# A change to a kernel

A Trainium2 kernel in raw Bass. Each change is traced through the code before it is run; then its result is given, and at the end why.

## The inputs

From the reference program:

~~~python
D_MODEL = 1024
BATCH = 1
SEQ = 256
DEPTH = 2
N_HEADS = 16
N_KV_GROUPS = 2
HEADS_PER_GROUP = N_HEADS // N_KV_GROUPS
HEAD_DIM = 64
N_KV_PARTS = 6
N_BRANCH = 3
L_CMP = 32
STRIDE_CMP = 16
L_SLC = 64
N_SEL = 16
WINDOW = 512
Q_CHUNK = 64
CONV_WIDTH = 31
FFN_HIDDEN = -(-(8 * D_MODEL) // (3 * 256)) * 256
EPS = 1e-6
NEG = -1e30
FORCE = 1e9
DEPTH_2 = 1
N_MEM = 256
D_MIX = D_MODEL
ML_HEADS = 4
ML_DH = D_MIX // 2 // ML_HEADS
ML_W = ML_HEADS * ML_DH
ML_CHUNK = 64
CONV_W = 4
FX_HEADS = 8
FX_DH = (D_MIX - ML_W) // FX_HEADS
FX_W = FX_HEADS * FX_DH
Q_BLOCK = 128
X_HEADS = 4
X_DH = D_MODEL // X_HEADS
D_FF = 4 * D_MODEL
IN_SIZES = (2 * ML_W, ML_W, ML_W, ML_HEADS, ML_HEADS, FX_W, FX_W, FX_W, FX_HEADS)
IN_COLS = 4 * ML_W + 2 * ML_HEADS + 3 * FX_W + FX_HEADS
_drawn_inputs = setup_inputs
def setup_inputs(seed=0):
    out = dict(first_inputs(seed))
    for name, value in second_inputs(seed + 1).items():
        if name != "x":
            out[name + "_2"] = value
    return out
def setup_inputs(seed=0):
    import zlib
    import numpy as np
    out = dict(_drawn_inputs(seed))
    spreads = {}
    factors = {'a_ln_b': 3.12,
     'cmp_pos_k': 8.0,
     'b_norm': 4.921,
     'ml_conv_b_2': 8.0,
     'ml_b_i_2': 64.0,
     'ml_b_f_2': 34.936,
     'fx_b_f_2': 26.168,
     'ln_x_2': 5.077,
     'ln_mem_2': 3.583}
    for name, (base, spread) in spreads.items():
        noise = np.random.default_rng([zlib.crc32(name.encode()), seed]).standard_normal(out[name].shape)
        drawn = base * np.exp(spread * noise) if base else spread * noise
        out[name] = __import__('jax').numpy.asarray(drawn.astype(out[name].dtype))
    for name, factor in factors.items():
        out[name] = (out[name] * factor).astype(out[name].dtype)
    return out
~~~

## The kernel

This version passes the check below. Parts that the changes do not touch are left out, as marked.

~~~python
from contextlib import ExitStack
import concourse.bass as bass
from concourse import mybir
F32 = mybir.dt.float32
F32R = mybir.dt.float32r
ACT = mybir.ActivationFunctionType
ALU = mybir.AluOpType
AX = mybir.AxisListType
P = 128
S, D = 256, 1024
TT = S // P
KT = D // P
EPS = 1e-6
NEG = -1e30
TAPS, TAPS2 = 31, 4
# ... lines 16 to 18 left out
HEADS, GROUPS, DH = 16, 2, 64
NCMP = 15
MLH, MLD = 4, 128
FXH = 8
XH = 4
# ... lines 24 to 26 left out
TAPG = 8
# ... lines 28 to 32 left out
CONV, FFN0, NSA, FFN1, MID, IN2, MEM, CROSS, FF, LAST = range(10)
def build_kernel(nc, a, out):
    col, n = {}, 0
    for name, rows in VECS:
        col[name] = n
# ... lines 38 to 40 left out
    with ctx:
        def sb(name, shape, dt=F32):
# ... lines 43 to 45 left out
        def sem(name):
            return ctx.enter_context(nc.semaphore(name))
# ... lines 48 to 54 left out
        actf = act[:, :]
        PAD = TAPS - 1
        u = sb("u", [P, KT, PAD + S])
        v = sb("v", [P, KT, S])
        vf = v[:, :, :].rearrange("p a b -> p (a b)")
        qT = sb("qT", [P, KT, S])
        qTf = qT[:, :, :].rearrange("p a b -> p (a b)")
        gain_row = sb("gain_row", [P, D])
        gain_ml = sb("gain_ml", [P, MLH * MLD])
        ident = sb("ident", [P, P])
        ones = sb("ones", [P, P])
        mean_w = sb("mean_w", [P, P])
        vecT = sb("vecT", [P, P])
        tapT = sb("tapT", [P, KT, TAPS + TAPS2])
# ... lines 69 to 73 left out
        nhalf = sb("nhalf", [P, 8])
        posT = sb("posT", [P, 2, 32])
        soft = sb("soft", [P, 2, 800])
        softf = soft[:, :, :].rearrange("p a b -> p (a b)")
        pt = sb("pt", [P, 2, 1024])
        ptf = pt[:, :, :].rearrange("p a b -> p (a b)")
        ssq = sb("ssq", [P, 20])
        msq = sb("msq", [P, 20])
        root_diag = sb("root_diag", [P, TT, P])
        rstd = sb("rstd", [P, 20])
        gates = sb("gates", [P, TT, 48])
        phi2 = sb("phi2", [P, 2, DH])
# ... lines 86 to 94 left out
        gate_bias = sb("gate_bias", [FXH, 3])
        gtok = sb("gtok", [P, TT, 16])
        bank = [ctx.enter_context(nc.psum_tensor(f"bank{i}", [P, 512], F32)) for i in range(8)]
        vecs = ptf[:, 0:P]
# ... lines 99 to 105 stand in the diff
        BIAS = 416
        biases = actf[:, 0:HEADS * BIAS].rearrange("p (h c) -> p h c", c=BIAS)
        k2 = vf[:, 0:1024].rearrange("p (g b k) -> p g b k", g=GROUPS, b=2)
        vtok = vf[:, 1024:1536].rearrange("p (t b c) -> p t b c", t=TT, b=2)
# ... lines 110 to 120 left out
        NSA_PIECES = [slice(256, 271), slice(0, 128), slice(128, 256),
                      slice(272, 287), slice(288, 544), slice(544, 800)]
        raw_loaded = [sem(f"raw_loaded{i}") for i in range(RAWS)]
        split_hi = sem("split_hi")
        split_lo = sem("split_lo")
# ... lines 126 to 131 stand in the diff
        gains_loaded = sem("gains_loaded")
# ... lines 133 to 136 left out
        conv_link = sem("conv_link")
        conv_dve = sem("conv_dve")
        silu_hi = sem("silu_hi")
        silu_lo = sem("silu_lo")
# ... lines 141 to 143 left out
        pool_step = sem("pool_step")
        consts_built = sem("consts_built")
        bias_built = sem("bias_built")
        h_ready = sem("h_ready")
        ss_ready = sem("ss_ready")
        ms_ready = sem("ms_ready")
        rstd_ready = sem("rstd_ready")
# ... lines 151 to 155 left out
        pre_turned = sem("pre_turned")
        pre_copied = sem("pre_copied")
        up_done = sem("up_done")
        gate_act = sem("gate_act")
        glu_done = sem("glu_done")
        diag_built = sem("diag_built")
        diag_used = sem("diag_used")
        conv_out = sem("conv_out")
# ... lines 164 to 169 stand in the diff
        silu_ready = sem("silu_ready")
        pads_zero = sem("pads_zero")
# ... lines 172 to 211 left out
        chunks, chunk_of, freed, is_split, used_cols = [], {}, [], [], []
# ... lines 213 to 222 left out
        def wide(stage, w, start, width, by=None):
# ... lines 224 to 294 left out
            def through(c):
                while at[0] <= min(c, len(chunks) - 1):
                    if is_split[at[0]]:
                        emit(at[0], nth[at[0]])
                    at[0] += 1
# ... lines 300 to 319 left out
            return [(t, c) for c in range(2) for t in range(TT)]
# ... lines 321 to 338 stand in the diff
                sp.dma_start(h[:, t, :], a["x"][0].rearrange("(t p) n -> p t n", p=P)[:, t, :]
                             ).then_inc(x_loaded[t], 16)
            for c, parts in enumerate(chunks):
                if c >= RAWS:
                    last = c - RAWS
                    if is_split[last]:
                        sp.wait_ge(split_lo, nth[last] + 1)
                    else:
# ... lines 347 to 352 stand in the diff
                             scaled[:, t, :]).then_inc(out_stored, 16)
# ... lines 354 to 363 stand in the diff
            nc.gpsimd.memset(valid[:, :], 1.0).then_inc(pool_step, 1)
            nc.gpsimd.memset(ones[:, :], 1.0).then_inc(pool_step, 1)
            nc.gpsimd.iota(dist8[:, 0:P], pattern=[[8, P]], base=0, channel_multiplier=-8,
                           allow_small_or_imprecise_dtypes=True).then_inc(pool_step, 1)
            nc.gpsimd.iota(dist8[:, P:3 * P], pattern=[[8, 2 * P]], base=-8 * P, channel_multiplier=-8,
                           allow_small_or_imprecise_dtypes=True).then_inc(pool_step, 1)
# ... lines 370 to 377 stand in the diff
            for m in (dist8, causal):
# ... lines 379 to 381 left out
            mask(causalT[:, 0:2 * P], [[1, 2 * P]], 0, -1)
# ... lines 383 to 399 stand in the diff
                slope = 2.0 ** (-8.0 * (i + 1) / HEADS)
# ... lines 401 to 407 left out
            nc.gpsimd.tensor_scalar(den[:, 4, :], den[:, 3, :], 1.0 / MLD, EPS, ALU.mult,
                                    ALU.add).then_inc(ml_ms, 1)
            pool.wait_ge(ml_ms, 1)
            nc.gpsimd.tensor_tensor(den[:, 5, :], den[:, 4, :], nhalf[:, :], ALU.pow).then_inc(ml_rstd, 1)
            for k in (CROSS, FF, LAST):
                root(k)
        @block.scalar
# ... lines 415 to 430 stand in the diff
                    sc.wait_ge(*freed[of_split[m - SPLITS]])
# ... lines 432 to 435 left out
            def squares(k, src, ready, between=None):
                idx = turning.index(k) if k in turning else None
                def diagonal(t):
                    if idx:
                        sc.wait_ge(turned, 4 * idx)
                    sc.wait_ge(rstd_ready, TT * k + t + 1)
                    nc.scalar.activation(root_diag[:, t, :], ident[:, :], ACT.Copy,
                                         scale=rstd[:, TT * k + t:TT * k + t + 1]).then_inc(root_diag_ready, 1)
                for t in range(TT):
                    ready(t)
                    nc.scalar.activation(scaled[:, t, :], src[:, t, :], ACT.Square, scale=D ** -0.5,
                                         accum_out=ssq[:, TT * k + t:TT * k + t + 1]).then_inc(ss_ready, 1)
# ... lines 448 to 468 left out
            sc.wait_ge(consts_built, 1)
            squares(CONV, h, lambda t: sc.wait_ge(x_loaded[t], 16))
# ... lines 471 to 483 stand in the diff
            for ft in range(KT):
# ... lines 485 to 487 left out
                    sc.wait_ge(glu_done, ft - 3)
# ... lines 489 to 505 stand in the diff
                                     ACT.Square).then_inc(squared, 1)
# ... lines 507 to 513 stand in the diff
                                     ).then_inc(silu_ready, 1)
            def ffn_act(which):
                stage = f"ffn{which}"
                for ft in range(FT):
# ... lines 518 to 520 left out
                    nc.scalar.activation(softf[:, b], bank[ft % 4][:, 0:S], ACT.Silu).then_inc(gate_act, 1)
# ... lines 522 to 534 left out
            for half in range(2):
                nc.scalar.activation(k2[DH * half:DH * half + DH, 1, :, :].rearrange("p b k -> p (b k)"),
                                     bank[5][DH:P, :], ACT.Copy).then_inc(kv_act, 1)
# ... lines 538 to 553 left out
            def nsa_exp(i):
                s = soft[:, i % 2, :]
                sc.wait_ge(shifted, i + 1)
                for n, piece in enumerate(NSA_PIECES):
                    x = nc.scalar.activation(s[:, piece], s[:, piece], ACT.Exp, scale=-1.0,
                                             bias=nmax[:, i % 2, n:n + 1], accum_out=rsum[:, i % 2, n:n + 1])
                x.then_inc(exp_done, 1)
            def nsa_evac(i):
                sc.wait_ge(p_turned, i + 1)
                if i >= 2:
                    sc.wait_ge(pv_done, i - 1)
                nc.scalar.activation(pt[:, i % 2, 384:768], bank[5][:, 0:384], ACT.Copy)
                nc.scalar.activation(pt[0:NCMP, i % 2, 768 + P:1024], bank[5][0:NCMP, 384:512],
                                     ACT.Copy).then_inc(pt_act, 1)
            def out_hi(pv, dst, src):
# ... lines 569 to 579 stand in the diff
            sc.wait_ge(shifted, HEADS)
# ... lines 581 to 587 left out
            sc.dma_start(gain_row[:, :], a["ln_f_2"].rearrange("(a n) -> a n", a=1)
                         .broadcast_to([P, D])).then_inc(last_gain_loaded, 16)
# ... lines 590 to 627 left out
            for i in range(MLH):
# ... lines 629 to 631 left out
                nc.scalar.activation(w[:, S:3 * P], w[:, S:3 * P], ACT.Exp,
                                     bias=rcol[:, 1, i:i + 1]).then_inc(ml_exp, 1)
            sc.wait_ge(ml_copied, MLH + 1)
            nc.scalar.activation(mlsq, num[:, :, 0:MLD], ACT.Square).then_inc(act_link, 1)
            def fx_exp(i):
                n, s = HEADS + i, soft[:, i % 2, :]
                sc.wait_ge(shifted, n + 1)
                nc.scalar.activation(s[:, 0:P], s[:, 0:P], ACT.Exp, scale=-1.0, bias=nmax[:, i % 2, 0:1],
                                     accum_out=rsum[:, i % 2, 0:1])
                nc.scalar.activation(s[:, P:3 * P], s[:, P:3 * P], ACT.Exp, scale=-1.0,
                                     bias=nmax[:, i % 2, 1:2],
                                     accum_out=rsum[:, i % 2, 1:2]).then_inc(exp_done, 1)
            def fx_evac(i):
                n = HEADS + i
                sc.wait_ge(p_turned, n + 1)
                if i < 2:
                    sc.wait_ge(ml_num, MLH)
                else:
                    sc.wait_ge(pv_done, n - 1)
# ... lines 651 to 660 stand in the diff
            for t in range(TT):
                sc.wait_ge(ml_turned, t + 1)
                nc.scalar.activation(xn[0][:, 0:MLH, tok(t)], bank[4 + t][:, :].rearrange("p (h c) -> p h c", h=MLH),
# ... lines 664 to 671 left out
            def x_exp(i):
                n = HEADS + FXH + i
                sc.wait_ge(shifted, n + 1)
                for t in range(TT):
                    x = nc.scalar.activation(soft[:, i % 2, S * t:S * t + S], bank[4 + i % 2][:, S * t:S * t + S],
                                             ACT.Exp, scale=XSCALE, bias=nmax[:, i % 2, 2 + t:3 + t],
                                             accum_out=rsum[:, i % 2, t:t + 1])
                x.then_inc(exp_done, 1)
# ... lines 680 to 684 left out
                nc.scalar.activation(pt[:, i % 2, 0:512], bank[6 + i % 2][:, :], ACT.Copy).then_inc(pt_act, 1)
# ... lines 686 to 695 stand in the diff
            h_squares(FF)
# ... lines 697 to 710 left out
        def _(ve):
            links = [0]
            def link(x):
                links[0] += 1
                x.then_inc(dve_link, 1)
                ve.wait_ge(dve_link, links[0])
# ... lines 717 to 734 left out
            def add(k):
                last = last_before(k)
                through(last + 1)
                for n, (t, c) in enumerate(ends(k)):
                    ve.wait_ge(acc_done, 4 * residuals.index(k) + n + 1)
                    part = h[:, t, 512 * c:512 * c + 512]
                    x = nc.vector.tensor_tensor(part, part, bank[4 + 2 * t + c][:, :], ALU.add)
                    if c == 1:
                        x.then_inc(h_ready, 1)
            nc.vector.memset(gate_bias[:, :], 0.0).then_inc(pads_zero, 1)
# ... lines 745 to 756 stand in the diff
                through(chunk_of["pw1"][ft] + 2)
                ve.wait_ge(gate_act, ft + 1)
                b = col["a_pw1_b"] + ft
                nc.vector.scalar_tensor_tensor(
# ... lines 761 to 775 stand in the diff
                        if j == 0:
# ... lines 777 to 787 stand in the diff
            for j in range(2):
# ... lines 789 to 801 stand in the diff
                part = (slice(None), slice(2 * g, 2 * g + 2))
                nc.vector.tensor_copy(xn[0][part], v[part]).then_inc(silu_hi, 1)
                ve.wait_ge(silu_hi, g + 1)
                less_hi(xn[1][part], v[part], xn[0][part]).then_inc(silu_lo, 1)
# ... lines 806 to 845 left out
            def nsa_shift(i):
                ve.wait_ge(score_done, i + 1)
                ve.wait_ge(bias_built, i + 1)
                if i >= 2:
                    ve.wait_ge(p_turned, i - 1)
                for n, piece in enumerate(NSA_PIECES):
                    t, branch = n // 3, n % 3
                    if branch == 0:
                        src, bias = bank[i % 2][:, piece], biases[:, i, 3 * P + 16 * t:3 * P + 16 * t + NCMP]
                    elif t == 0:
                        src, bias = bank[i % 2][:, piece], biases[:, i, 0:P]
                    else:
                        src, bias = bank[2 + i % 2][:, S * (branch - 1):S * branch], biases[:, i, P:3 * P]
                    x = nc.vector.tensor_tensor_reduce(out=soft[:, i % 2, piece], in0=src, in1=bias,
                                                       scale=-DH ** -0.5, scalar=3e38, op0=ALU.add, op1=ALU.min,
                                                       accum_out=nmax[:, i % 2, n:n + 1])
                x.then_inc(shifted, 1)
            def nsa_weigh(i):
                ve.wait_ge(exp_done, i + 1)
                b = i % 2
                link(nc.vector.reciprocal(rcol[:, 0, 0:6], rsum[:, b, :]))
                link(nc.vector.tensor_tensor(coef[:, b, :].rearrange("p (t n) -> p t n", t=TT),
                                             rcol[:, 0, 0:6].rearrange("p (t n) -> p t n", t=TT),
                                             gate_of[:, :, :, i], ALU.mult))
                for n, piece in enumerate(NSA_PIECES):
                    x = nc.vector.tensor_scalar(soft[:, b, piece], soft[:, b, piece], coef[:, b, n:n + 1],
                                                None, ALU.mult)
                x.then_inc(weighed, 1)
            def nsa_evac(i):
                ve.wait_ge(p_turned, i + 1)
                if i >= 2:
                    ve.wait_ge(pv_done, i - 1)
                nc.vector.tensor_copy(pt[:, i % 2, 0:384], bank[4][:, 0:384])
                nc.vector.tensor_copy(pt[0:NCMP, i % 2, 768:768 + P], bank[4][0:NCMP, 384:512]).then_inc(pt_dve, 1)
            def nsa_out(ft):
# ... lines 881 to 892 stand in the diff
            norm(FFN1)
            glu(1)
            add(MID)
            through(last_before(MID) + 2)
            ve.wait_ge(gains_loaded, 32)
            for t in range(TT):
                ve.wait_ge(rstd_ready, TT * MID + t + 1)
# ... lines 900 to 905 left out
            for group in range(2):
                through(chunk_of["ml_qk"][2 * group + 1] + 2)
                ve.wait_ge(in2_act, 2 * group + 2)
                for j in range(TAPS2):
                    for f in range(4):
                        ft = 4 * group + f
                        src = u[:, ft, PAD - TAPS2 + 1 + j:PAD - TAPS2 + 1 + j + S]
# ... lines 913 to 1011 left out
            def fx_shift(i):
                n = HEADS + i
                ve.wait_ge(score_done, n + 1)
                if i >= 2:
                    ve.wait_ge(p_turned, n - 1)
                s, b = soft[:, i % 2, :], bank[2 * (i % 2)]
                nc.vector.tensor_tensor_reduce(out=s[:, 0:P], in0=b[:, 0:P], in1=causal[:, 0:P],
                                               scale=-DH ** -0.5, scalar=3e38, op0=ALU.add, op1=ALU.min,
                                               accum_out=nmax[:, i % 2, 0:1])
                nc.vector.tensor_tensor_reduce(out=s[:, P:3 * P], in0=b[:, P:3 * P], in1=causal[:, P:3 * P],
                                               scale=-DH ** -0.5, scalar=3e38, op0=ALU.add, op1=ALU.min,
                                               accum_out=nmax[:, i % 2, 1:2]).then_inc(shifted, 1)
            def row_weigh(n, i, pieces):
                ve.wait_ge(exp_done, n + 1)
                link(nc.vector.reciprocal(coef[:, i % 2, 0:2], rsum[:, i % 2, 0:2]))
                for t, piece in enumerate(pieces):
                    x = nc.vector.tensor_scalar(soft[:, i % 2, piece], soft[:, i % 2, piece],
                                                coef[:, i % 2, t:t + 1], None, ALU.mult)
                x.then_inc(weighed, 1)
# ... lines 1031 to 1041 stand in the diff
                    ve.wait_ge(act_link, 4)
                    nc.vector.tensor_reduce(den[:, 3, :], mlsq, AX.X, ALU.add).then_inc(ml_sq, 1)
# ... lines 1044 to 1052 left out
            for t in range(TT):
                ve.wait_ge(o_hi, HEADS // 2 + FXH // 2 + t + 1)
                less_hi(xn[1][:, 0:MLH, tok(t)], bank[4 + t][:, :].rearrange("p (h c) -> p h c", h=MLH),
                        xn[0][:, 0:MLH, tok(t)]).then_inc(ml_ready, 1)
            norm(CROSS)
            through(chunk_of["xo"][2])
            def x_shift(i):
                ve.wait_ge(score_done, HEADS + FXH + i + 1)
                link(nc.vector.tensor_reduce(nmax[:, i % 2, 0:2], bank[4 + i % 2][:, :]
                                             .rearrange("p (t m) -> p t m", t=TT), AX.X, ALU.max, negate=True))
                nc.vector.tensor_scalar(nmax[:, i % 2, 2:4], nmax[:, i % 2, 0:2], XSCALE, None,
                                        ALU.mult).then_inc(shifted, 1)
            def x_out(i):
# ... lines 1066 to 1076 stand in the diff
            norm(FF)
            for g in range(D_FF // S):
                through(chunk_of["ff_in"][g] + 2)
                n, b = UP0["ff"] + g, slice(512 * (g % 4), 512 * (g % 4) + 512)
# ... lines 1081 to 1090 left out
            for t in range(TT):
                ve.wait_ge(rstd_ready, TT * LAST + t + 1)
# ... lines 1093 to 1096 left out
        def _(te):
            mm = nc.tensor.matmul
# ... lines 1099 to 1108 left out
            def used(c, x):
# ... lines 1110 to 1114 left out
            def part(pair, *index):
                return [x[index] for x in pair]
            ALL = slice(None)
            def turn(k, src=h):
                idx = turning.index(k)
                for t in range(TT):
                    te.wait_ge(root_diag_ready, TT * idx + t + 1)
                    for kt in range(KT):
                        x = mm(bank[kt // 2][:, S * (kt % 2) + P * t:S * (kt % 2) + P * t + P],
                               src[:, t, P * kt:P * kt + P], root_diag[:, t, :], start=True, stop=True)
                        if t == TT - 1 and kt % 2:
                            x.then_inc(turned, 1)
            def features(dst, w, c0, ready=None):
                for kt in range(KT):
                    if ready is not None and kt % 2 == 0:
                        te.wait_ge(xn_ready, ready + kt // 2 + 1)
# ... lines 1131 to 1138 stand in the diff
            def feature_pair(stage, n, b, before=None, ready=None):
                c, w = weights(stage, n, KT)
# ... lines 1141 to 1145 left out
            def by_token(stage, n, b0, b1, each=None):
                for half in range(2):
# ... lines 1148 to 1152 left out
                    if not (half and each):
                        used(c, x)
            def residual_product(stage, bias=False, ready=None):
# ... lines 1156 to 1169 stand in the diff
                            used(c, x)
            def down(stage, g, count, ready):
                c, w = weights(stage, g, 2)
                te.wait_ge(ffa_ready, ready)
                for t in range(TT):
                    for half in range(2):
                        for q in range(2):
                            kt = 2 * g + q
                            x = mm3(bank[4 + 2 * t + half][:, :], part(ffa, ALL, kt % 4, tok(t)),
                                    part(w, ALL, q, slice(512 * half, 512 * half + 512)),
                                    kt == 0, kt == count - 1)
                        if kt == count - 1:
                            x.then_inc(acc_done, 1)
# ... lines 1183 to 1232 stand in the diff
                for g in range(FC + 1):
# ... lines 1234 to 1495 left out
~~~

## The check

Each version is built for the chip and then run in the instruction-level simulator with its race detector on. The run must end, and the outputs must be finite and agree with the reference within bounds. A version can fail by a data race, a semaphore race, a deadlock, NaN or inf, wrong values, a read of memory that it has not written, or a refusal by the build. The simulator fills memory that was never written with NaN and refuses most reads of bytes that still belong to an earlier tile. The race detector takes semaphore waits and drains, with what follows from them, as order. Queue order serves between TensorE's matmuls and transposes, except in the row-tile case below; on another engine it does not order a compute instruction's write after an earlier compute instruction's read, whatever the distance. It also counts as data races, when nothing orders them, two engines on one PSUM bank and 32-partition quadrant, reads included; two matmuls from different row tiles of one tiling mode into one bank and quadrant; and two Pool instructions in which different Q7 cores both read or both write the same 16 partitions, the cores being counted from each operand's start partition. A wait on an engine's compute instruction covers its earlier compute instructions. Most reads of SBUF or PSUM bytes last written under another tensor's name are refused, padding included.

## Change 1, to the kernel above

~~~diff
--- before.py
+++ after.py
@@ -99,7 +99,9 @@
         taps = softf[0:TAPS + TAPS2, 0:D]
         pos = ptf[0:32, 256:512]
         pw2_row = qT[0:1, 0:4, :].rearrange("p a b -> p (a b)")
-        CONV_DVE = 5
+        CONV_DVE, SHARED, SHARED_TAPS = 4, 4, 16
+        pe_taps = {ft: list(range(SHARED_TAPS if ft == SHARED else 0, TAPS)) for ft in range(CONV_DVE, KT)}
+        groups = [(ft, js[i:i + TAPG]) for ft, js in pe_taps.items() for i in range(0, len(js), TAPG)]
         NDIAG = 7
         diag = actf[:, 0:NDIAG * TAPG * P].rearrange("p (g t c) -> p g t c", t=TAPG, c=P)
         window = softf[:, 0:2 * 32 * NCMP].rearrange("p (b l n) -> p b l n", b=2, l=32)
@@ -126,6 +128,7 @@
         slots_used = sem("slots_used")
         x_loaded = [sem("x_loaded0"), sem("x_loaded1")]
         vecs_loaded = sem("vecs_loaded")
+        taps_loaded = sem("taps_loaded")
         vecs_loaded_pool = sem("vecs_loaded_pool")
         small_loaded = sem("small_loaded")
         mem_loaded = sem("mem_loaded")
@@ -164,6 +167,7 @@
         stat_done = sem("stat_done")
         centred = sem("centred")
         squared = sem("squared")
+        squares_summed = sem("squares_summed")
         std_ready = sem("std_ready")
         rstd_row = sem("rstd_row")
         normed = sem("normed")
@@ -321,18 +325,18 @@
         def tok(t):
             return slice(P * t, P * t + P)
         block = ctx.enter_context(nc.Block())
-        loads = []
+        vec_loads, tap_loads = [], []
         for name, rows in VECS:
             s = a[name]
-            loads.append((vecs[col[name]:col[name] + rows, :],
-                          s.rearrange("(k p) -> k p", p=P) if len(s.shape) == 1 else
-                          s.rearrange("a (k p) -> (a k) p", p=P)))
-        loads.append((taps[0:TAPS, :], a["a_dw_w"][0]))
-        loads.append((taps[TAPS:TAPS + TAPS2, :], a["ml_conv_w_2"][0]))
+            vec_loads.append((vecs[col[name]:col[name] + rows, :],
+                              s.rearrange("(k p) -> k p", p=P) if len(s.shape) == 1 else
+                              s.rearrange("a (k p) -> (a k) p", p=P)))
+        tap_loads.append((taps[0:TAPS, :], a["a_dw_w"][0]))
+        tap_loads.append((taps[TAPS:TAPS + TAPS2, :], a["ml_conv_w_2"][0]))
         for b, name in enumerate(("cmp_pos_k", "cmp_pos_v")):
             for g in range(2):
-                loads.append((pos[:, P * b + DH * g:P * b + DH * g + DH], a[name]))
-        pool_loads, act_loads = loads[0::2], loads[1::2]
+                tap_loads.append((pos[:, P * b + DH * g:P * b + DH * g + DH], a[name]))
+        pool_loads, act_loads = vec_loads[0:4], vec_loads[4:]
         @block.sync
         def _(sp):
             for t in range(TT):
@@ -347,6 +351,9 @@
                         sp.wait_ge(*freed[last])
                 for place, src in parts:
                     sp.dma_start(place(raw[c % RAWS]), src).then_inc(raw_loaded[c % RAWS], 16)
+                if c == 0:
+                    for dst, src in tap_loads:
+                        sp.dma_start(dst, src).then_inc(taps_loaded, 16)
             for t in range(TT):
                 sp.wait_ge(out_ready, t + 1)
                 sp.dma_start(out[0].rearrange("(t p) n -> p t n", p=P)[:, t, :],
@@ -354,10 +361,23 @@
             sp.wait_ge(out_stored, 32)
         @block.gpsimd
         def _(pool):
+            nc.gpsimd.memset(ident[:, :], 0.0).then_inc(pool_step, 1)
+            nc.gpsimd.memset(nhalf[:, :], -0.5).then_inc(pool_step, 1)
+            pool.wait_ge(pool_step, 2)
+            nc.gpsimd.affine_select(out=ident[:, :], in_=ident[:, :], compare_op=ALU.not_equal, fill=1.0,
+                                    base=0, pattern=[[-1, P]], channel_multiplier=1).then_inc(consts_built, 1)
             for dst, src in pool_loads:
                 pool.dma_start(dst, src).then_inc(vecs_loaded_pool, 16)
-            nc.gpsimd.memset(ident[:, :], 0.0).then_inc(pool_step, 1)
-            nc.gpsimd.memset(nhalf[:, :], -0.5).then_inc(pool_step, 1)
+            def root(k):
+                for t in range(TT):
+                    c = TT * k + t
+                    pool.wait_ge(ss_ready, c + 1)
+                    nc.gpsimd.tensor_scalar(msq[:, c:c + 1], ssq[:, c:c + 1], EPS, None,
+                                            ALU.add).then_inc(ms_ready, 1)
+                    pool.wait_ge(ms_ready, c + 1)
+                    nc.gpsimd.tensor_tensor(rstd[:, c:c + 1], msq[:, c:c + 1], nhalf[:, 0:1],
+                                            ALU.pow).then_inc(rstd_ready, 1)
+            root(CONV)
             nc.gpsimd.memset(mean_w[:, :], 1.0 / D).then_inc(pool_step, 1)
             nc.gpsimd.memset(causal[:, :], 0.0).then_inc(pool_step, 1)
             nc.gpsimd.memset(causalT[:, :], 0.0).then_inc(pool_step, 1)
@@ -370,8 +390,6 @@
             nc.gpsimd.iota(dist8c[:, :, :], pattern=[[-8 * P, 2], [128, 16]], base=8 * 31,
                            channel_multiplier=-8, allow_small_or_imprecise_dtypes=True).then_inc(pool_step, 1)
             pool.wait_ge(pool_step, 10)
-            nc.gpsimd.affine_select(out=ident[:, :], in_=ident[:, :], compare_op=ALU.not_equal, fill=1.0,
-                                    base=0, pattern=[[-1, P]], channel_multiplier=1).then_inc(consts_built, 1)
             def mask(m, pattern, base, step):
                 nc.gpsimd.affine_select(out=m, in_=m, compare_op=ALU.is_ge, fill=NEG, base=base,
                                         pattern=pattern, channel_multiplier=step).then_inc(consts_built, 1)
@@ -383,17 +401,7 @@
             mask(causalT[:, 2 * P:3 * P], [[1, P]], 0, -1)
             nc.gpsimd.affine_select(out=valid[:, :], in_=valid[:, :], compare_op=ALU.is_ge, fill=0.0,
                                     base=-31, pattern=[[0, 1]], channel_multiplier=1).then_inc(consts_built, 1)
-            def root(k):
-                for t in range(TT):
-                    c = TT * k + t
-                    pool.wait_ge(ss_ready, c + 1)
-                    nc.gpsimd.tensor_scalar(msq[:, c:c + 1], ssq[:, c:c + 1], EPS, None,
-                                            ALU.add).then_inc(ms_ready, 1)
-                    pool.wait_ge(ms_ready, c + 1)
-                    nc.gpsimd.tensor_tensor(rstd[:, c:c + 1], msq[:, c:c + 1], nhalf[:, 0:1],
-                                            ALU.pow).then_inc(rstd_ready, 1)
-            for k in (CONV, FFN0):
-                root(k)
+            root(FFN0)
             pool.wait_ge(h_ready, h_count(FFN0, 1))
             pool.wait_ge(consts_built, 9)
             for i in range(HEADS):
@@ -415,16 +423,6 @@
         def _(sc):
             for dst, src in act_loads:
                 sc.dma_start(dst, src).then_inc(vecs_loaded, 16)
-            for b, name in enumerate(("phi_k_w2", "phi_v_w2")):
-                for g in range(2):
-                    sc.dma_start(phi2[DH * g:DH * g + DH, b, :], a[name]).then_inc(small_loaded, 16)
-            sc.dma_start(pw2_row, a["a_pw2_b"]).then_inc(small_loaded, 16)
-            sc.wait_ge(pads_zero, 1)
-            for b, (name, m) in enumerate((("fx_b_f_2", FXH), ("ml_b_f_2", MLH), ("ml_b_i_2", MLH))):
-                sc.dma_start(gate_bias[0:m, b:b + 1], a[name].rearrange("a n -> n a")).then_inc(small_loaded, 16)
-            sc.dma_start(gain_row[:, :], a["final_norm"].rearrange("(a n) -> a n", a=1)
-                         .broadcast_to([P, D])).then_inc(gains_loaded, 16)
-            sc.dma_start(gain_ml[:, :], a["ml_norm_2"].broadcast_to([P, MLH * MLD])).then_inc(gains_loaded, 16)
             def split(c, m):
                 sc.wait_ge(raw_loaded[c % RAWS], loads_through(c))
                 if m >= SPLITS:
@@ -471,13 +469,21 @@
             through(0)
             sc.wait_ge(pre_copied, 1)
             take_hi(CONV)
-            sc.wait_ge(pre_copied, 3)
+            for b, name in enumerate(("phi_k_w2", "phi_v_w2")):
+                for g in range(2):
+                    sc.dma_start(phi2[DH * g:DH * g + DH, b, :], a[name]).then_inc(small_loaded, 16)
+            sc.dma_start(pw2_row, a["a_pw2_b"]).then_inc(small_loaded, 16)
+            sc.wait_ge(pads_zero, 1)
+            for b, (name, m) in enumerate((("fx_b_f_2", FXH), ("ml_b_f_2", MLH), ("ml_b_i_2", MLH))):
+                sc.dma_start(gate_bias[0:m, b:b + 1], a[name].rearrange("a n -> n a")).then_inc(small_loaded, 16)
+            sc.dma_start(gain_row[:, :], a["final_norm"].rearrange("(a n) -> a n", a=1)
+                         .broadcast_to([P, D])).then_inc(gains_loaded, 16)
+            sc.dma_start(gain_ml[:, :], a["ml_norm_2"].broadcast_to([P, MLH * MLD])).then_inc(gains_loaded, 16)
             def diagonals(g):
-                ft, m = CONV_DVE + g // 4, min(TAPG, TAPS - TAPG * (g % 4))
+                ft, js = groups[g]
                 if g >= NDIAG:
                     sc.wait_ge(diag_used, g - NDIAG + 1)
-                for q in range(m):
-                    j = TAPG * (g % 4) + q
+                for q, j in enumerate(js):
                     x = nc.scalar.activation(diag[:, g % NDIAG, q, :], ident[:, :], ACT.Copy,
                                              scale=tapT[:, ft, j:j + 1])
                 x.then_inc(diag_built, 1)
@@ -489,17 +495,22 @@
                 nc.scalar.activation(softf[:, S * (ft % 4):S * (ft % 4) + S], bank[ft % 4][:, S:2 * S], ACT.Sigmoid,
                                      bias=vecT[:, col["a_pw1_b"] + 8 + ft:col["a_pw1_b"] + 9 + ft]
                                      ).then_inc(gate_act, 1)
+                if ft == 0:
+                    sc.wait_ge(pre_copied, 3)
                 if ft < NDIAG:
                     diagonals(ft)
             through(chunk_of["pw2"][2])
+            built = NDIAG
             for ft in range(CONV_DVE, KT):
-                n = ft - CONV_DVE
-                for g in range(NDIAG, 4 * (KT - CONV_DVE)):
-                    if (g - NDIAG) // 4 == n:
-                        diagonals(g)
-                sc.wait_ge(diag_used, 4 * (n + 1))
-                nc.scalar.activation(v[:, ft, :], bank[4 + n][:, 0:S], ACT.Identity,
-                                     bias=vecT[:, col["a_dw_b"] + ft:col["a_dw_b"] + ft + 1]).then_inc(conv_out, 1)
+                used = max(g for g in range(len(groups)) if groups[g][0] == ft) + 1
+                while built < min(used + NDIAG, len(groups)):
+                    diagonals(built)
+                    built += 1
+                if ft != SHARED:
+                    sc.wait_ge(diag_used, used)
+                    nc.scalar.activation(v[:, ft, :], bank[ft][:, 0:S], ACT.Identity,
+                                         bias=vecT[:, col["a_dw_b"] + ft:col["a_dw_b"] + ft + 1]
+                                         ).then_inc(conv_out, 1)
             for j in range(2):
                 sc.wait_ge(centred, j + 1)
                 nc.scalar.activation(actf[:, D * j:D * j + D], vf[:, D * j:D * j + D],
@@ -507,7 +518,7 @@
             sc.wait_ge(rstd_row, 1)
             nc.scalar.activation(softf[:, 0:S], softf[:, 0:S], ACT.Sqrt).then_inc(std_ready, 1)
             for ft in range(KT):
-                sc.wait_ge(normed, ft // 4 + 1)
+                sc.wait_ge(normed, ft // 2 + 1)
                 nc.scalar.activation(v[:, ft, :], v[:, ft, :], ACT.Silu,
                                      bias=vecT[:, col["a_ln_b"] + ft:col["a_ln_b"] + ft + 1],
                                      scale=vecT[:, col["a_ln_g"] + ft:col["a_ln_g"] + ft + 1]
@@ -569,11 +580,11 @@
                 sc.wait_ge(pv_done, pv)
                 nc.scalar.activation(dst, src, ACT.Copy).then_inc(o_hi, 1)
             nsa_exp(0)
-            through(chunk_of["gates"][0] + 3)
+            nsa_exp(1)
             for i in range(HEADS):
-                if i + 1 < HEADS:
-                    nsa_exp(i + 1)
                 nsa_evac(i)
+                if i + 2 < HEADS:
+                    nsa_exp(i + 2)
                 if i % 2 == 0 and i:
                     out_hi(i, xn[0][:, i // 2 - 1, :], bank[6 + (i // 2 - 1) % 2][:, 0:S])
             out_hi(HEADS, xn[0][:, HEADS // 2 - 1, :], bank[7][:, 0:S])
@@ -651,10 +662,11 @@
                 nc.scalar.activation(pt[:, i % 2, 0:3 * P], bank[6 + i % 2][:, 0:3 * P],
                                      ACT.Copy).then_inc(pt_act, 1)
             fx_exp(0)
+            fx_exp(1)
             for i in range(FXH):
-                if i + 1 < FXH:
-                    fx_exp(i + 1)
                 fx_evac(i)
+                if i + 2 < FXH:
+                    fx_exp(i + 2)
                 if i % 2 == 0 and i:
                     out_hi(HEADS + i, xn[0][:, 3 + i // 2, :], bank[1 + 2 * ((i // 2 - 1) % 2)][:, 0:S])
             out_hi(HEADS + FXH, xn[0][:, KT - 1, :], bank[3][:, 0:S])
@@ -686,10 +698,11 @@
             def x_out_hi(i):
                 out_hi(HEADS + FXH + i + 1, xn[0][:, 2 * i:2 * i + 2, :].rearrange("p f t -> p (f t)"), bank[i][:, :])
             x_exp(0)
+            x_exp(1)
             for i in range(XH):
-                if i + 1 < XH:
-                    x_exp(i + 1)
                 x_evac(i)
+                if i + 2 < XH:
+                    x_exp(i + 2)
                 if i:
                     x_out_hi(i - 1)
             x_out_hi(XH - 1)
@@ -745,12 +758,7 @@
             nc.vector.memset(u[:, :, 0:PAD], 0.0).then_inc(pads_zero, 1)
             ve.wait_ge(pre_turned, 1)
             nc.vector.tensor_copy(vecT[:, :], bank[4][:, 0:P]).then_inc(pre_copied, 1)
-            ve.wait_ge(pre_turned, 2)
-            nc.vector.tensor_copy(tapT[:, :, :].rearrange("p k c -> p (k c)"),
-                                  bank[5][:, 0:KT * (TAPS + TAPS2)]).then_inc(pre_copied, 1)
-            ve.wait_ge(pre_turned, 3)
-            nc.vector.tensor_copy(posT[:, :, :].rearrange("p b l -> p (b l)"), bank[6][:, 0:64]).then_inc(pre_copied, 1)
-            ve.wait_ge(pre_copied, 3)
+            ve.wait_ge(pre_copied, 1)
             through(0)
             take(CONV)
             def glu_pw1(ft):
@@ -761,15 +769,23 @@
                     out=u[:, ft, PAD:PAD + S], in0=bank[ft % 4][:, 0:S], scalar=vecT[:, b:b + 1],
                     in1=softf[:, S * (ft % 4):S * (ft % 4) + S], op0=ALU.add, op1=ALU.mult).then_inc(glu_done, 1)
             glu_pw1(0)
+            ve.wait_ge(pre_turned, 2)
+            nc.vector.tensor_copy(tapT[:, :, :].rearrange("p k c -> p (k c)"),
+                                  bank[5][:, 0:KT * (TAPS + TAPS2)]).then_inc(pre_copied, 1)
+            ve.wait_ge(pre_turned, 3)
+            nc.vector.tensor_copy(posT[:, :, :].rearrange("p b l -> p (b l)"), bank[6][:, 0:64]).then_inc(pre_copied, 1)
             glu_pw1(1)
+            ve.wait_ge(pre_copied, 3)
             tasks = [lambda ft=ft: glu_pw1(ft) for ft in range(2, KT)]
             tasks += [lambda j=j: through(chunk_of["pw2"][j]) for j in range(3)]
             ve.wait_ge(glu_done, 2)
-            taps_before = 0
-            for fts in ((0, 1), (2, 3), (4,)):
+            taps_done, tap_done = 0, {}
+            for fts in ((0, 1), (2, 3, SHARED)):
                 for j in range(TAPS):
                     if j % 4 == 3 and tasks:
                         tasks.pop(0)()
+                    if SHARED in fts and j == SHARED_TAPS:
+                        fts = fts[:-1]
                     for f, ft in enumerate(fts):
                         tap, dst, src = tapT[:, ft, j:j + 1], v[:, ft, :], u[:, ft, j:j + S]
                         b = col["a_dw_b"] + ft
@@ -777,11 +793,19 @@
                             ve.wait_ge(glu_done, ft + 1)
                             x = nc.vector.tensor_scalar(dst, src, tap, vecT[:, b:b + 1], ALU.mult, ALU.add)
                         else:
-                            ve.wait_ge(conv_link, taps_before + len(fts) * (j - 1) + f + 1)
+                            ve.wait_ge(conv_link, tap_done[ft])
                             x = nc.vector.scalar_tensor_tensor(out=dst, in0=src, scalar=tap, in1=dst,
                                                                op0=ALU.mult, op1=ALU.add)
-                        x.then_inc(conv_dve if j == TAPS - 1 else conv_link, 1)
-                taps_before += len(fts) * (TAPS - 1)
+                        if j == TAPS - 1:
+                            x.then_inc(conv_dve, 1)
+                        else:
+                            taps_done += 1
+                            tap_done[ft] = taps_done
+                            x.then_inc(conv_link, 1)
+            ve.wait_ge(diag_used, 1 + max(g for g in range(len(groups)) if groups[g][0] == SHARED))
+            ve.wait_ge(conv_link, tap_done[SHARED])
+            nc.vector.tensor_tensor(v[:, SHARED, :], v[:, SHARED, :], bank[SHARED][:, 0:S],
+                                    ALU.add).then_inc(conv_dve, 1)
             for task in tasks:
                 task()
             ve.wait_ge(stat_done, 1)
@@ -789,13 +813,17 @@
                 part = v[:, 4 * j:4 * j + 4, :]
                 nc.vector.tensor_tensor(part, part, bank[0][:, 0:S].unsqueeze(1).broadcast_to([P, 4, S]),
                                         ALU.subtract).then_inc(centred, 1)
+            ve.wait_ge(squared, 2)
+            for width in (4 * S, 2 * S):
+                link(nc.vector.tensor_tensor(actf[:, 0:width], actf[:, 0:width], actf[:, width:2 * width], ALU.add))
+            nc.vector.tensor_tensor(actf[:, 0:S], actf[:, 0:S], actf[:, S:2 * S], ALU.add).then_inc(squares_summed, 1)
             ve.wait_ge(stat_done, 2)
             nc.vector.tensor_scalar(softf[:, 0:S], bank[1][:, 0:S], EPS, None, ALU.add).then_inc(rstd_row, 1)
             ve.wait_ge(std_ready, 1)
             link(nc.vector.reciprocal(softf[:, S:2 * S], softf[:, 0:S]))
-            for j in range(2):
-                part = v[:, 4 * j:4 * j + 4, :]
-                nc.vector.tensor_tensor(part, part, softf[:, S:2 * S].unsqueeze(1).broadcast_to([P, 4, S]),
+            for j in range(4):
+                part = v[:, 2 * j:2 * j + 2, :]
+                nc.vector.tensor_tensor(part, part, softf[:, S:2 * S].unsqueeze(1).broadcast_to([P, 2, S]),
                                         ALU.mult).then_inc(normed, 1)
             for g in range(4):
                 ve.wait_ge(silu_ready, 2 * g + 2)
@@ -881,12 +909,14 @@
                 ve.wait_ge(o_hi, ft + 1)
                 less_hi(xn[1][:, ft, :], bank[6 + ft % 2][:, 0:S], xn[0][:, ft, :]).then_inc(o_ready, 1)
             nsa_shift(0)
-            through(chunk_of["gates"][0] + 3)
+            nsa_shift(1)
+            nsa_weigh(0)
             for i in range(HEADS):
+                nsa_evac(i)
                 if i + 1 < HEADS:
-                    nsa_shift(i + 1)
-                nsa_weigh(i)
-                nsa_evac(i)
+                    nsa_weigh(i + 1)
+                if i + 2 < HEADS:
+                    nsa_shift(i + 2)
                 if i % 2 and i > 1:
                     nsa_out(i // 2 - 1)
             nsa_out(HEADS // 2 - 1)
@@ -1031,11 +1061,16 @@
             def fx_out(j):
                 ve.wait_ge(o_hi, HEADS // 2 + j + 1)
                 less_hi(xn[1][:, 4 + j, :], bank[1 + 2 * (j % 2)][:, 0:S], xn[0][:, 4 + j, :]).then_inc(o_ready, 1)
+            def fx_weigh(i):
+                row_weigh(HEADS + i, i, (slice(0, P), slice(P, 3 * P)))
             fx_shift(0)
+            fx_shift(1)
+            fx_weigh(0)
             for i in range(FXH):
                 if i + 1 < FXH:
-                    fx_shift(i + 1)
-                row_weigh(HEADS + i, i, (slice(0, P), slice(P, 3 * P)))
+                    fx_weigh(i + 1)
+                if i + 2 < FXH:
+                    fx_shift(i + 2)
                 if i % 2 and i > 1:
                     fx_out(i // 2 - 1)
                 if i == 1:
@@ -1066,11 +1101,16 @@
                 ve.wait_ge(o_hi, HEADS // 2 + FXH // 2 + TT + i + 1)
                 less_hi(xn[1][:, 2 * i:2 * i + 2, :].rearrange("p f t -> p (f t)"), bank[i][:, :],
                         xn[0][:, 2 * i:2 * i + 2, :].rearrange("p f t -> p (f t)")).then_inc(o_ready, 1)
+            def x_weigh(i):
+                row_weigh(HEADS + FXH + i, i, (slice(0, S), slice(S, 2 * S)))
             x_shift(0)
+            x_shift(1)
+            x_weigh(0)
             for i in range(XH):
                 if i + 1 < XH:
-                    x_shift(i + 1)
-                row_weigh(HEADS + FXH + i, i, (slice(0, S), slice(S, 2 * S)))
+                    x_weigh(i + 1)
+                if i + 2 < XH:
+                    x_shift(i + 2)
                 if i:
                     x_out(i - 1)
             x_out(XH - 1)
@@ -1131,8 +1171,10 @@
                     x = mm3(dst, part(w, ALL, kt, slice(c0, c0 + P)), part(xn, ALL, kt, ALL),
                             kt == 0, kt == KT - 1)
                 return x
-            def tokens(dst, w, cols, t, k0=0, k1=KT, first=True):
+            def tokens(dst, w, cols, t, k0=0, k1=KT, first=True, ready=None):
                 for kt in range(k0, k1):
+                    if ready:
+                        te.wait_ge(*ready(kt))
                     x = mm3(dst, part(xn, ALL, kt, tok(t)), part(w, ALL, kt - k0, cols),
                             kt == 0 and first, kt == KT - 1)
                 return x
@@ -1156,14 +1198,13 @@
                 for col_half in range(2):
                     for half in range(2):
                         c, w = weights(stage, 2 * col_half + half, 4)
-                        if col_half == 0 and ready:
-                            te.wait_ge(*ready[half])
                         for t in range(TT):
                             dst = bank[4 + 2 * t + col_half][:, :]
                             if bias and half == 0:
                                 mm(dst, ones[0:1, :], pw2_row[0:1, 512 * col_half:512 * col_half + 512],
                                    start=True, stop=False)
-                            x = tokens(dst, w, ALL, t, 4 * half, 4 * half + 4, first=not bias)
+                            x = tokens(dst, w, ALL, t, 4 * half, 4 * half + 4, first=not bias,
+                                       ready=ready if col_half == 0 and t == 0 else None)
                             if half:
                                 x.then_inc(acc_done, 1)
                         if half == 0:
@@ -1183,50 +1224,49 @@
                 if 2 * g + 2 < count:
                     used(c, x)
             te.wait_ge(consts_built, 1)
-            turn(CONV)
             te.wait_ge(vecs_loaded, 16 * len(act_loads))
             te.wait_ge(vecs_loaded_pool, 16 * len(pool_loads))
             nc.tensor.transpose(bank[4][:, 0:P], vecs, ident[:, :]).then_inc(pre_turned, 1)
-            m = TAPS + TAPS2
-            for k in range(KT):
-                x = nc.tensor.transpose(bank[5][:, m * k:m * k + m], taps[:, P * k:P * k + P], ident[0:m, 0:m])
-            x.then_inc(pre_turned, 1)
-            for b in range(2):
-                x = nc.tensor.transpose(bank[6][:, 32 * b:32 * b + 32], pos[:, P * b:P * b + P], ident[0:32, 0:32])
-            x.then_inc(pre_turned, 1)
+            turn(CONV)
+            def turn_taps():
+                te.wait_ge(taps_loaded, 16 * len(tap_loads))
+                m = TAPS + TAPS2
+                for k in range(KT):
+                    x = nc.tensor.transpose(bank[5][:, m * k:m * k + m], taps[:, P * k:P * k + P], ident[0:m, 0:m])
+                x.then_inc(pre_turned, 1)
+                for b in range(2):
+                    x = nc.tensor.transpose(bank[6][:, 32 * b:32 * b + 32], pos[:, P * b:P * b + P], ident[0:32, 0:32])
+                x.then_inc(pre_turned, 1)
             for ft in range(KT):
                 feature_pair("pw1", ft, ft % 4, (glu_done, ft - 3) if ft >= 4 else None,
                              xn_before[CONV] if ft == 0 else None)
+                if ft == 0:
+                    turn_taps()
             def mean(ft, dst, src, stage):
                 x = mm(dst, mean_w[:, :], src, start=ft == 0, stop=ft == KT - 1)
                 if ft == KT - 1:
                     x.then_inc(stat_done, 1)
-            for ft in range(CONV_DVE, KT):
-                n = ft - CONV_DVE
+            te.wait_ge(pads_zero, 2)
+            for g, (ft, js) in enumerate(groups):
                 te.wait_ge(glu_done, ft + 1)
-                te.wait_ge(pads_zero, 2)
-                for j in range(TAPS):
-                    g = 4 * n + j // TAPG
-                    if j % TAPG == 0:
-                        te.wait_ge(diag_built, g + 1)
-                    x = mm(bank[4 + n][:, 0:S], diag[:, g % NDIAG, j % TAPG, :], u[:, ft, j:j + S],
-                           start=j == 0, stop=j == TAPS - 1)
-                    if j % TAPG == TAPG - 1 or j == TAPS - 1:
-                        x.then_inc(diag_used, 1)
+                te.wait_ge(diag_built, g + 1)
+                for q, j in enumerate(js):
+                    x = mm(bank[ft][:, 0:S], diag[:, g % NDIAG, q, :], u[:, ft, j:j + S],
+                           start=j == pe_taps[ft][0], stop=j == TAPS - 1)
+                x.then_inc(diag_used, 1)
             te.wait_ge(glu_done, KT)
-            for n in range(KT - CONV_DVE):
-                te.wait_ge(conv_out, n + 1)
-                mm(bank[0][:, 0:S], mean_w[:, :], v[:, CONV_DVE + n, :], start=n == 0, stop=False)
-            for ft in range(CONV_DVE):
-                te.wait_ge(conv_dve, ft + 1)
-                x = mm(bank[0][:, 0:S], mean_w[:, :], v[:, ft, :], start=False, stop=ft == CONV_DVE - 1)
+            order = list(range(SHARED + 1, KT)) + list(range(SHARED + 1))
+            for n, ft in enumerate(order):
+                if ft > SHARED:
+                    te.wait_ge(conv_out, ft - SHARED)
+                else:
+                    te.wait_ge(conv_dve, ft + 1)
+                x = mm(bank[0][:, 0:S], mean_w[:, :], v[:, ft, :], start=n == 0, stop=n == KT - 1)
             x.then_inc(stat_done, 1)
-            for ft in range(KT):
-                te.wait_ge(squared, ft // 4 + 1)
-                x = mm(bank[1][:, 0:S], mean_w[:, :], actf[:, S * ft:S * ft + S], start=ft == 0, stop=ft == KT - 1)
-            x.then_inc(stat_done, 1)
+            te.wait_ge(squares_summed, 1)
+            mm(bank[1][:, 0:S], mean_w[:, :], actf[:, 0:S], start=True, stop=True).then_inc(stat_done, 1)
             te.wait_ge(small_loaded, 16 * 8)
-            residual_product("pw2", bias=True, ready=[(silu_lo, 2), (silu_lo, 4)])
+            residual_product("pw2", bias=True, ready=lambda kt: (silu_lo, kt // 2 + 1))
             def ffn(k, which):
                 stage = f"ffn{which}"
                 turn(k)
~~~

### Trace

1. Hunks in order.
- Constants: CONV_DVE 5 to 4; SHARED=4 with 16 taps on VectorE and the rest on TensorE; lists `pe_taps`, `groups`.
- New semaphores `taps_loaded`, `squares_summed`.
- Loads split: `vec_loads` on Pool (4) and ACT; `tap_loads` on SP after chunk 0, into `taps`=softf[0:35, 0:1024] and `pos`=ptf[0:32, 256:512].
- Pool: ident built first, behind `pool_step` 2; `root(CONV)` moved ahead of the mean_w, ones and mask memsets; root(FFN0) stays late.
- ACT: small loads moved after take_hi(CONV); `wait_ge(pre_copied, 3)` moved behind the first sigmoid; diagonals by group; conv evacuation skips SHARED; finer `normed` waits; exp/evac loops reordered for NSA, fx, x.
- VectorE: tapT/posT copies moved after glu_pw1(0); taps loop with `tap_done`; SHARED sum from bank 4; squares tree; normed in four parts; loops reordered.
- TensorE: vec transpose ahead of turn(CONV); `turn_taps()` after feature_pair 0; conv by group; new mean order; one matmul for squares; per-kt `ready`.

2. Groups by hand. SHARED gives taps 16..30, 15 of them, so groups of 8 and 7; ft 5, 6, 7 give 8, 8, 8, 7 each; 14 groups. ACT builds 0..6 in the pw1 loop. At ft=4 used=2, so groups 7 and 8 are built, waiting `diag_used` 1 and 2. At ft=5 used=6, groups up to 12, waiting at most 6. At ft=6 used=10, group 13, waiting 7. TensorE walks the groups in order and needs only `diag_built`, so no cycle appears. `start=j == pe_taps[ft][0]` is tap 16 for ft 4 and 0 otherwise, and stop is tap 30. The counts agree.

3. Does the VectorE chain name the right counts? First trip fts=(0,1): conv_link 1 for ft 0, 2 for ft 1, and so on; 60 in total. In the second set, SHARED leaves at j=16 after 16 taps, with `tap_done[4]` set by tap 15. All increments are by VectorE in program order, and each `wait_ge(conv_link, tap_done[ft])` names that row's last count. conv_dve runs ft 0, 1, 2, 3, then SHARED, so TensorE's `wait_ge(conv_dve, ft + 1)` matches. The SHARED add reads bank 4 after `diag_used` 2, its last group. It takes one PSUM input and one SBUF input, which is legal.

4. Squares tree: actf holds 2048 columns of squares; adds of 1024, 512 and 256 columns leave the sum in 0:256, linked between steps, with `squares_summed` before TensorE reads. It starts from `squared` 2. No fault there. `normed` reaches 4 and ACT waits `ft // 2 + 1`, at most 4. `silu_lo` is waited as `kt // 2 + 1`, at most 4, which matches four increments.

5. Moved taps: who reads and who overwrites softf[0:35, 0:1024]? The DMA on SP writes it with `taps_loaded`; six loads give 96, which TensorE awaits in full. The reader is
`nc.tensor.transpose(bank[5][:, m * k:m * k + m], taps[:, P * k:P * k + P], ident[0:m, 0:m])`,
now run from `turn_taps()` after `feature_pair("pw1", 0, ...)`. The first sigmoid writes
`softf[:, S * (ft % 4):S * (ft % 4) + S]`, which for ft=0 is columns 0:256 on all 128 partitions. Those bytes are taps columns 0:256, read by transposes k=0 and k=1.
Before the change `sc.wait_ge(pre_copied, 3)` preceded every sigmoid, and pre_copied 3 follows pre_turned 3, hence the transposes. The new wait is inside `if ft == 0:` after the activation, so it protects only ft 1 onward.

6. Can another wait order sigmoid 0 after the transposes or the taps DMA? ACT has so far waited on consts_built, x_loaded, `raw_loaded`, rstd_ready, `pre_copied` 1 (only the vecs copy), the take_hi waits and `pads_zero`. The sigmoid's input is bank 0, finished by feature_pair 0, which comes before `turn_taps()` on TensorE, so waiting for that product covers nothing after it. Lines 485 to 487 are left out. VectorE cannot supply the order either: `glu_pw1(0)` waits `gate_act` 1, the sigmoid itself, and only then comes `ve.wait_ge(pre_turned, 2)`. A wait for pre_copied 2 before sigmoid 0 would in fact be a cycle, since that copy stands behind glu_pw1(0).
So the activation's write is unordered with the TensorE reads. If it lands first, depthwise taps for channels 0 to 255 are sigmoid values. On any schedule the accesses are unordered, which is a race.

7. A second place: mean_w and ones. Previously the ident affine_select stood behind `pool_step` 10, so `te.wait_ge(consts_built, 1)` covered the mean_w and ones memsets. Now that count follows only `pool_step` 2, and mean_w is written after root(CONV). TensorE reads mean_w in `mm(bank[0][:, 0:S], mean_w[:, :], v[:, ft, :], ...)` behind conv_out, conv_dve, glu_done and pads_zero, all from ACT and VectorE. The only later Pool signals those engines have met in the printed lines are rstd_ready 1 and 2, given before the mean_w memset. The same holds for `ones[0:1, :]` in the pw2 product. The Trainium skill's overview says the engines run in parallel and synchronise only through semaphores, so lateness is not order. This is another unordered write and read.

8. Remaining places. root(CONV) reads nhalf behind `pool_step` 2. The vec transpose uses bank 4 while turn(CONV) uses banks 0 to 3. NSA: VectorE runs shift(0), shift(1), weigh(0), evac(0), weigh(1), shift(2); shift(2) waits `p_turned` 1, after which soft slot 0 is free. ACT runs exp(0), exp(1), evac(0), exp(2). exp(2) needs shift(2), which needs evac(0)'s p_turned 1, so no circle. fx and x have the same shape; TensorE's order there is left out.

9. Weighing: no deadlock is seen. The race of steps 5 and 6 comes first, at the first sigmoid; the mean_w one follows later in the conv. Both are unordered on every schedule, though the first may also spoil values. The forecast is a report of a data race on the softf columns shared by taps and the first sigmoid.

Verdict before the run: it fails with a data race (chance of passing: 4 in 100).

### Result

The version failed with a data race.

~~~text
RaceCondition: Single-core race (core 0)
WRITE(soft) without proper synchronization with prior op READ(soft) which is PE instruction #66, but this WRITE is only synchronized with PE instructions through #65.
Prior Instruction I-3949 :  PE Matmult wait:S[taps_loaded]>=96 out=[dt.float32@bank5_set:[[512, 128], [1, 35]]] in=[dt.float32@ident_set:[[128, 35], [1, 35]], dt.float32@soft_set:[[1600, 35], [1, 128]]] start_tensor_calc=True stop_tensor_calc=True is_transpose=True tile_size=(64, 128) tile_position=(0, 0) 
Current Instruction I-647 : ACT Activation wait:S[up_done]>=1 out=[dt.float32@soft_set:[[1600, 128], [1, 256]]] in=[dt.float32@bank0_set+256:[[512, 128], [1, 256]], dt.float32@vecT_set+16:[[128, 128], [1, 1]], 1, 0] func=ActivationFunctionType.Sigmoid  update:S[gate_act]++1
~~~

## Trying a fix

Steps 5 and 6 found it: ACT's WRITE I-647, sigmoid 0 behind `up_done` 1, reaches PE only through #65, while transpose #66, I-3949, reads `taps`. A repair must supply `pre_turned` 3 before sigmoid 0. Step 7's `mean_w` and `ones` need a later `consts_built` count on TensorE.

~~~diff
--- before.py
+++ after.py
@@ -493,4 +493,6 @@
                 if ft >= 4:
                     sc.wait_ge(glu_done, ft - 3)
+                if ft == 0:
+                    sc.wait_ge(pre_turned, 3)
                 nc.scalar.activation(softf[:, S * (ft % 4):S * (ft % 4) + S], bank[ft % 4][:, S:2 * S], ACT.Sigmoid,
                                      bias=vecT[:, col["a_pw1_b"] + 8 + ft:col["a_pw1_b"] + 9 + ft]
@@ -1256,4 +1258,5 @@
                 x.then_inc(diag_used, 1)
             te.wait_ge(glu_done, KT)
+            te.wait_ge(consts_built, 2)
             order = list(range(SHARED + 1, KT)) + list(range(SHARED + 1))
             for n, ft in enumerate(order):
~~~

`pre_turned` 3 follows `taps_loaded` 96 and every transpose, and TensorE reaches it without sigmoid 0, so no cycle arises. `consts_built` 2 comes from the first mask, behind `pool_step` 10, and so covers both memsets; Pool needs nothing from the mean products to get there. The main risk is a second fault in the reordered fx loop or in TensorE lines left out, where the removed `through` calls or `ml_num` may matter. Chance of passing: 80 in 100.

The patched version passed the check.

The run confirms the two waits together; neither was run alone, so the `consts_built` one is not proven, and the patched version was not run on a chip. The words "must supply `pre_turned` 3" above are too strict: `pre_turned` 2 already follows every transpose that reads `taps`, and the third count follows the transposes of `pos`, which lies in `ptf`, where sigmoid 0 does not write. The patch cures the fault: sigmoid 0 gives up its overlap with the tap transposes, while the first pw1 pair still runs ahead of them. Calling `turn_taps()` before that pair would also mend it, at the cost of that overlap.

## Why change 1 failed

The deciding rule comes from the check: engines are ordered by semaphore waits and drains, with what follows from them, and a wait on an engine's compute instruction covers its earlier compute instructions, not its later ones. Before the change, `sc.wait_ge(pre_copied, 3)` stood ahead of every sigmoid, and those copies follow the transposes.

A chip can be harmed: the Trainium skill's big-picture page calls unsynchronised concurrent access a real hazard, and the sigmoid could overwrite the taps of channels 0 to 255 before they are read. That was not run.

The trace in hindsight. The forecast was right. Step 5 decided it; step 6 rightly found that the first pair's completion covers nothing after it. Lines it could not see stood before the sigmoid; the message's "only synchronized with PE instructions through #65" settles that doubt.

Step 7's second fault is not in this message. In the printed lines the early ident lets `consts_built` 1 precede the `mean_w` and `ones` memsets. The patched version closes it with a wait for 2 on TensorE, but no run tested that fault by itself.

Step 8 is false in "fx and x have the same shape": neither VectorE loop, as printed, has an evac call as NSA's does, and `x_shift` has no `p_turned` wait. Step 2 is also false in "needs only `diag_built`": each group on TensorE first waits `te.wait_ge(glu_done, ft + 1)`, and `pads_zero` comes before the loop. Its conclusion stands, since the patched version keeps these waits and ends. The counts of 14 groups, 60 links in the first trip and 96 for the tap loads hold.

To carry over. When a producer, a reader or a wait is moved later in a kernel that reuses buffers, list every alias of the staging buffer and check that each later write to its bytes is still ordered after their last read, by its own wait or by what follows from others. When a signal is moved earlier, list what its old position also covered.
